# A change to a kernel

A Trainium2 kernel in Tile for eight cores. Each change is traced through the code before it is run; then its result is given, and at the end why.

## The inputs

From the reference program:

~~~python
D_MODEL = 1024
BATCH = 1
SEQ = 256
DEPTH = 2
GRID_W = 64
HEAD_DIM = 64
A_Q_HEADS = 8
A_KV_HEADS = 2
ROPE_THETA = 10000.0
Q_BLOCK = 128
B_HEADS = 4
WIN_R = 8
WIN_C = 16
C_HEADS = 4
CONV_K = 5
GDN_CHUNK = 64
N_EXPERTS = 32
N_GROUPS = 8
TOP_K = 2
D_EXPERT = 512
DN_ALPHA = (2 * DEPTH) ** 0.25
DN_BETA = (8 * DEPTH) ** -0.25
A_Q_W = A_Q_HEADS * HEAD_DIM
A_KV_W = A_KV_HEADS * HEAD_DIM
B_W = B_HEADS * HEAD_DIM
C_W = C_HEADS * HEAD_DIM
IN_SPLITS = (A_Q_W, A_KV_W, A_KV_W,
             B_W, B_W, B_W,
             C_W, C_W, C_W, C_W,
             C_HEADS, C_HEADS, C_HEADS, C_HEADS,
             3 * D_MODEL)
IN_VALUE_BLOCKS = (2, 5, 8)
D_IN = sum(IN_SPLITS)
kernel_name = "hybrid_gqa_natten_gdn_moe_deepnorm"
F32 = jnp.float32
~~~

The reference program's inputs, by name, type and shape, before any split over the cores:

~~~text
x: bfloat16 [1, 256, 1024]
ln0_g: bfloat16 [1024]
ln0_b: bfloat16 [1024]
w_in: bfloat16 [2, 1024, 5648]
q_norm_g: bfloat16 [2, 64]
k_norm_g: bfloat16 [2, 64]
na_rpb: bfloat16 [2, 4, 15, 31]
conv_w: bfloat16 [2, 5, 768]
A_log: bfloat16 [2, 2, 4]
dt_bias: bfloat16 [2, 2, 4]
gdn_norm_g: bfloat16 [2, 64]
w_branch_a: bfloat16 [2, 512, 1024]
w_branch_b: bfloat16 [2, 256, 1024]
w_branch_c: bfloat16 [2, 256, 1024]
w_out: bfloat16 [2, 1024, 1024]
ln1_g: bfloat16 [2, 1024]
ln1_b: bfloat16 [2, 1024]
w_router: bfloat16 [1024, 32]
router_bias: bfloat16 [32]
w1: bfloat16 [2, 32, 1024, 512]
w3: bfloat16 [2, 32, 1024, 512]
w2: bfloat16 [2, 32, 512, 1024]
ln2_g: bfloat16 [2, 1024]
ln2_b: bfloat16 [2, 1024]
~~~

## The kernel

This version passes the check below. Parts that the changes do not touch are left out, as marked.

~~~python
from contextlib import ExitStack
import numpy as np
import concourse.bass as bass
from concourse import mybir
F32 = mybir.dt.float32
F32R = mybir.dt.float32r
BF = mybir.dt.bfloat16
ACT = mybir.ActivationFunctionType
ALU = mybir.AluOpType
AX = mybir.AxisListType
MUL, ADD, SUB, MAX, MIN, EQ, GE, GT = (
    ALU.mult, ALU.add, ALU.subtract, ALU.max, ALU.min, ALU.is_equal, ALU.is_ge, ALU.is_gt,
)
ALPHA = 4.0 ** 0.25
NEG = -1.0e30
CAP = 64
GROUPS = [list(range(8))]
DUMP = None
NOSYNC = mybir.DependencyInfo(mybir.DependencyClass.NoSync, mybir.DependencyReason.DATA)
SYNC = mybir.DependencyInfo(mybir.DependencyClass.Sync, mybir.DependencyReason.DATA)
def input_shard_spec():
    all8 = ("core_a", "core_b", "hbm")
    return {
        "x": (None, all8, None),
        "na_rpb": (None, ("core_a", "core_b"), None, None),
        "A_log": (None, "hbm", ("core_a", "core_b")),
        "dt_bias": (None, "hbm", ("core_a", "core_b")),
        "w1": (None, all8, None, None),
        "w3": (None, all8, None, None),
        "w2": (None, all8, None, None),
    }
def _pack(c):
    offs, cols, o = {}, [], 0
    for k, v in c.items():
        v = np.asarray(v, np.float32)
        offs[k] = (o, v.shape[-1])
        o += v.shape[-1]
        cols.append(v)
    return offs, np.ascontiguousarray(np.concatenate(cols, -1))
# ... lines 40 to 110 left out
def kernel(tc, ins, outs):
    nc = tc.nc
    V, S, G, PE = nc.vector, nc.scalar, nc.gpsimd, nc.tensor
    dbg = {}
    with ExitStack() as st:
        cp = st.enter_context(tc.tile_pool(name="cp", bufs=1))
        wp = st.enter_context(tc.tile_pool(name="wp", bufs=1))
        ep = st.enter_context(tc.tile_pool(name="ep", bufs=8))
        wk = st.enter_context(tc.tile_pool(name="wk", bufs=1))
# ... lines 120 to 122 left out
        PB = {"mix": {"g": 3, "a": 2, "b": 1, "m": 2}, "moe": {"w": 4, "o": 2, "m": 2}}
        def PS(tag="m", dt=F32, kind=[None]):
            cnt[0] += 1
            return ppool[0].tile([128, 512 if dt != BF else 1024], dt, tag=tag, bufs=PB[phase[0]][tag], name=f"ps{tag}{cnt[0]}")
        phase = ["mix"]
        def T(shape, tag, dt=F32, pool=None):
            cnt[0] += 1
            return (pool or cur[0]).tile(shape, dt, tag=tag, name=f"{tag}_{cnt[0]}")
        def dump(n, ap):
            if DUMP is not None and (DUMP is True or n in DUMP):
                if ap.dtype == F32R:
                    ap = ap.bitcast(F32)
                d = nc.dram_tensor("dbg_" + n, list(ap.shape), ap.dtype)
                nc.sync.dma_start(out=d[:], in_=ap)
                dbg[n] = "dbg_" + n
        def mm(out, lhsT, rhs, start, stop, **kw):
            return PE.matmul(out, lhsT=lhsT, rhs=rhs, start=start, stop=stop, **kw)
        def f32(ap):
            return ap.bitcast(F32) if ap.dtype == F32R else ap
        gate = [None]
        def order(late, early):
            tc.add_manual_dep(late.ins, early.ins.name, NOSYNC, reason="order on one engine")
        def ldma(out, in_, eng=None):
            i = (eng or nc.sync).dma_start(out=out, in_=in_)
            if gate[0] is not None:
                tc.add_manual_dep(i.ins, gate[0].ins.name, SYNC, reason="load behind exchange")
            return i
# ... lines 150 to 156 left out
        def load_in(l):
            W = {}
# ... lines 159 to 198 left out
        def load_rpb(l, W):
            hk = T([64, 5, 64], "hk", BF, wp)
            rap = ins["na_rpb"][l, 0, bass.ds(podd * 2 + 4, 5), :]
            ldma(hk[:], bass.AP(rap.tensor, rap.offset - 48, [[1, 64], [31, 5], [1, 64]]))
            W["hk"] = hk
        def load_br(l):
            wbr = T([128, 8, 1024], "wbr", BF, wp)
            ldma(wbr[:, 0:4, :], ins["w_branch_a"][l].rearrange("(h p) n -> p h n", p=128))
            ldma(wbr[:, 4:6, :], ins["w_branch_b"][l].rearrange("(h p) n -> p h n", p=128))
            ldma(wbr[:, 6:8, :], ins["w_branch_c"][l].rearrange("(h p) n -> p h n", p=128))
            wo = T([128, 8, 1024], "wo", BF, wp)
            ldma(wo[:], ins["w_out"][l].rearrange("(k p) n -> p k n", p=128))
            return wbr, wo
        def load_ew(l, i):
            e, j = i // 3, i % 3
            if j < 2:
                a = T([128, 8, 512], "ew", BF, ep)
            else:
                a = T([128, 4, 1024], "ew", BF, ep)
            ldma(a[:], ins[("w1", "w3", "w2")[j]][l, e].rearrange("(k p) n -> p k n", p=128))
            return a
# ... lines 220 to 240 left out
        K = {}
# ... lines 242 to 254 left out
        lnp = {}
        def sigm3(src, dst, shape, tag, sl=slice(0, 128), lns=None, act=False, after=None):
            c = T([128] + shape[1:], tag)
            if act:
# ... lines 259 to 297 left out
        def hi_add(hs):
            def f(t, b):
                bb = b.unsqueeze(2).to_broadcast([128, 8, 32])
                V.tensor_tensor(hs[:, :, 0:32], t, bb, op=ADD)
                V.tensor_tensor(t, t, bb, op=ADD)
            return f
        def split(src, hs, eng=None):
            (V.tensor_copy if eng is None else eng)(hs[:, :, 0:32], src)
            return V.tensor_tensor(hs[:, :, 32:64], src, hs[:, :, 0:32], op=SUB)
        def exchange(pairs, src=None, **kw):
            if src is not None:
                pairs = [(pairs, src)]
            dsts = [d for d, _ in pairs]
            with tc.collective(replica_groups=GROUPS, shared_outs=dsts, sems=1) as cc:
                (recv,) = cc.sems
                inc = 0
                for d, s in pairs:
                    inc += cc.remote_dma_broadcast_einops(d, s, remote_sem=recv, **kw)
                cc.wait_inc(recv, inc, acquire=dsts)
        def open_ag():
            hag = T([128, 2, 8, 256], "hag", BF, wk)
            ces = ExitStack()
            cc = ces.enter_context(tc.collective(replica_groups=GROUPS, shared_outs=[hag[:]], sems=2))
            return hag, cc, ces
        def warm(src, n, tag="m"):
            ps = PS(tag)
            for _ in range(n):
                mm(ps[0:64, 0:src.shape[1]], src[:, 0:64], src, True, True)
# ... lines 326 to 374 left out
        def attend(scores, nt, va, tg, pt, rq=None):
            m = T([128, 2], "atm" + tg)
            V.tensor_reduce(m[:, 0:nt], scores, axis=AX.X, op=MAX, negate=True)
            P = T([128, nt, 256], "y2" + tg, F32R)
# ... lines 379 to 404 left out
            PT = T([128, nt * 256], "sA" + tg, F32R)
# ... lines 406 to 410 left out
        H = slice(64, 128)
        L = slice(0, 64)
# ... lines 413 to 415 left out
        for l in range(2):
            scope = ExitStack()
            phase[0] = "mix"
            cur[0] = scope.enter_context(tc.tile_pool(name=f"mix{l}", bufs=1, reuse_waits="tile"))
            ppool[0] = scope.enter_context(tc.tile_pool(name=f"pmix{l}", bufs=1, space=bass.MemoryType.PSUM, reuse_waits="tile"))
            W = Wn
            if l == 0:
                AG = open_ag()
# ... lines 424 to 444 left out
                def load_small():
                    for i, n in enumerate(("ln1_g", "ln1_b", "ln2_g", "ln2_b")):
                        ldma(vr1[16 * i:16 + 16 * i, :], ins[n].rearrange("l (k p) -> (l k) p", p=128))
                    ldma(wr[:], ins["w_router"].rearrange("(k p) n -> p k n", p=128))
                    ldma(rb[:], ins["router_bias"][:].partition_broadcast(128))
# ... lines 450 to 463 left out
            def zproj():
                pz = PS("m")
                for j in range(2):
                    for k in range(8):
                        mm(pz[:, j * 64:(j + 1) * 64], W["wz"][:, k, j * 128:(j + 1) * 128], hs[:, k, :], k == 0, k == 7)
                zv = T([128, 2, 32], "zv")
                V.tensor_reduce(zv[:], pz[:, 0:128].rearrange("p (h a t) -> p h t a", h=2, a=2), axis=AX.X, op=ADD)
                zs = T([128, 2, 32], "zs")
                sigm3(zv[:], zs[:], [128, 2, 32], "zc")
                V.tensor_tensor(zs[:], zs[:], zv[:], op=MUL)
                return zs
            if l:
                zs = zproj()
            def proj(out, w, c0, c1, after=None, nh=2):
                i = 0
                for hl in range(nh):
                    for k in range(8):
                        ins_ = mm(out, w[:, k, c0:c1], hag[:, hl, k, :], i == 0, i == 8 * nh - 1)
                        if after is not None and i == 4:
                            order(ins_, after)
                        i += 1
                return ins_
            pcv = PS("g")
            mark = proj(pcv[0:66, 0:256], W["wc"], 128, 194)
            pcq = PS("g")
            proj(pcq[:, 0:256], W["wc"], 0, 128)
            gate[0] = mark
            wbr, wo = load_br(l)
            EX = [load_ew(l, i) for i in range(4)]
            gate[0] = None
            xq = T([128, 2, 260], "xq", BF)
            xv = T([64, 260], "xv")
            G.memset(xq[:, :, 0:2], 0.0)
            G.memset(xq[:, :, 258:260], 0.0)
            G.memset(xv[:, 0:2], 0.0)
            G.memset(xv[:, 258:260], 0.0)
            with tc.high_priority():
                xg = T([128, 256], "xg")
                V.tensor_copy(xg[64:66, :], pcv[64:66, 0:256])
                S.copy(xv[:, 2:258], pcv[0:64, 0:256])
                pX = PS("a")
                for t in range(2):
                    mm(pX[:, 2 * t:2 * t + 2], xg[64:66, t * 128:(t + 1) * 128], K["ident"][64:66, 64:66], True, True)
                X2 = T([128, 2, 2], "X2")
                V.tensor_copy(X2[:], pX[:, 0:4].rearrange("p (t a) -> p t a", t=2))
                S.copy(xq[:, 0, 2:258], pcq[:, 0:256])
                V.tensor_tensor(xq[:, 1, 2:258], pcq[:, 0:256], xq[:, 0, 2:258], op=SUB)
            Yr = T([128, 8, 64], "Yr")
            YrC = T([128, 8, 32], "YrC")
            gr = T([128, 768], "wc", F32, wp)
            ces = ExitStack()
            cc = ces.enter_context(tc.collective(replica_groups=GROUPS, shared_outs=[Yr[:], YrC[:], gr[:]], sems=4))
            pqk = PS("m")
            for half in range(2):
                proj(pqk[:, half * 256:(half + 1) * 256], W["wq"], half * 128, (half + 1) * 128)
            Xa = T([128, 512], "Xa", F32)
            xac = S.copy(Xa[:], pqk[:])
            va = T([128, 2, 2, 128], "va", F32R)
            for tt in range(2):
                ps = PS("m")
                i = 0
                for hl in range(2):
                    for k in range(8):
                        mm(ps[:, 0:128], hag[:, hl, k, tt * 128:(tt + 1) * 128], W["wt"][:, k, :], i == 0, i == 15)
                        i += 1
                S.copy(va[:, :, tt, :].rearrange("p a (d c) -> p a d c", d=2),
                       ps[:, 0:128].rearrange("p (a c) -> p a c", a=2).unsqueeze(2).to_broadcast([128, 2, 2, 64]))
            hp = ExitStack()
            hp.enter_context(tc.high_priority())
            pyq = PS("g")
            for j in range(10):
                mm(pyq[:, 0:256], W["dq"][:, j % 5, :], xq[:, j // 5, j % 5:j % 5 + 256], j == 0, j == 9)
            sg1 = T([128, 256], "sg1")
            sigm3(pyq[:, 0:256], sg1[:], [128, 256], "sgc1")
            yq = T([128, 256], "yq")
            V.tensor_tensor(yq[:], pyq[:, 0:256], sg1[:], op=MUL)
            sq_ = T([128, 256], "sqq", F32R)
            S.activation(sq_[:], yq[:], ACT.Square)
            pn = PS("g")
            mm(pn[:, 0:256], blkr[:], sq_[:], True, True)
            S.activation(sg1[:], pn[:, 0:256], ACT.Ln, bias=K["e6"])
            S.activation(sg1[:], sg1[:], ACT.Exp, scale=-0.5, bias=K["lnq"])
            qkn = T([128, 256], "qkn", F32)
            V.tensor_tensor(qkn[:], yq[:], sg1[:], op=MUL)
            yc = T([64, 256], "yc")
            V.tensor_scalar(yc[:], xv[:, 0:256], W["cwq"][0:64, 1, 0:1], None, op0=MUL)
            for j in range(1, 5):
                V.scalar_tensor_tensor(yc[:], xv[:, j:j + 256], W["cwq"][0:64, 1, j:j + 1], yc[:], op0=MUL, op1=ADD)
            sg2 = T([64, 256], "sg2")
            sigm3(yc[:], sg2[:], [64, 256], "sgc2", slice(0, 64))
            yv = T([64, 256], "yv", F32)
            V.tensor_tensor(yv[:], yc[:], sg2[:], op=MUL)
            dump(f"qkn{l}", qkn[:]); dump(f"yv{l}", yv[:])
            V.tensor_scalar(X2[:, :, 1], X2[:, :, 1], W["dtb"][:], None, op0=ADD)
            la = T([128, 2, 2], "la")
            V.scalar_tensor_tensor(la[:], X2[:], -1.0, X2[:], op0=MUL, op1=MAX)
            S.activation(la[:], la[:], ACT.Exp, scale=-1.0)
            S.activation(la[:], la[:], ACT.Ln, bias=1.0)
            gl = T([128, 2, 2], "gl")
            V.scalar_tensor_tensor(gl[:, :, 0], X2[:, :, 1], 0.0, la[:, :, 1], op0=MAX, op1=ADD)
            V.tensor_scalar(gl[:, :, 0], gl[:, :, 0], W["nA"][:], None, op0=MUL)
            V.scalar_tensor_tensor(gl[:, :, 1], X2[:, :, 0], 0.0, la[:, :, 0], op0=MIN, op1=SUB)
            glh = T([128, 2, 2, 2], "glh", BF)
            V.tensor_copy(glh[:, 0], gl[:])
            V.tensor_tensor(glh[:, 1], gl[:], glh[:, 0], op=SUB)
            prow = PS("a")
            for t in range(2):
                o = t * 256
                for i in range(2):
                    mm(prow[:, o:o + 256], glh[:, i, t, 0:1].to_broadcast([128, 128]), ub2[:].rearrange("p a b -> p (a b)"), i == 0, False, skip_group_check=True)
                for i in range(2):
                    mm(prow[:, o:o + 128], glh[:, i, t, 1:2].to_broadcast([128, 128]), identb, False, i == 1, skip_group_check=True)
            rowv = prow[:].rearrange("p (t a c) -> p t a c", t=2, a=2)
            pc = PS("a")
            for i in range(2):
                mm(pc[:, 0:2], ub2[:, 0, :], glh[:, i, :, 0], i == 0, i == 1)
            for i in range(2):
                mm(pc[:, 2:4], blkb[:], glh[:, i, :, 0], i == 0, i == 1)
            for i in range(4):
                t = i % 2
                mm(pc[:, 4:8], glh[:, i // 2, t, 0:1].to_broadcast([128, 128]), smb[:, 4 * t:4 * t + 4], i == 0, i == 3)
            cc_ = T([128, 8], "cc")
            V.tensor_copy(cc_[:], pc[:, 0:8])
            gc, glast = cc_[:, 0:2], cc_[:, 2:4]
            cols = T([128, 5, 2], "cols")
            V.tensor_scalar(cols[:, 0, :], gc, -1.0, None, op0=MUL)
            V.tensor_tensor(cols[:, 1, :], gc, gl[:, :, 1], op=ADD)
            V.tensor_tensor(cols[:, 2, :], glast, gc, op=SUB)
            V.tensor_copy(cols[:, 3, :], gc)
            V.tensor_copy(cols[:, 4, :], gl[:, :, 1])
            ecol = T([128, 4, 2], "ecol")
            S.activation(ecol[:], cols[:, 1:5, :], ACT.Exp)
            beg, ekp, eg, bcol = ecol[:, 0, :], ecol[:, 1, :], ecol[:, 2, :], ecol[:, 3, :]
            egl = T([128, 4], "egl")
            S.activation(egl[:], cc_[:, 4:8], ACT.Exp)
            D = T([128, 2, 3, 128], "D")
            V.tensor_tensor(D[:, :, 0:2, :].rearrange("p t a c -> p t (a c)"), rowv.rearrange("p t a c -> p t (a c)"),
                            K["m2"].unsqueeze(1).to_broadcast([128, 2, 256]), op=ADD)
            V.scalar_tensor_tensor(D[:, :, 2, :], rowv[:, :, 1, :], -1.0, K["ms_lo"].unsqueeze(1).to_broadcast([128, 2, 128]), op0=MUL, op1=ADD)
            for t in range(2):
                S.activation(D[:, t, 0:2, :], D[:, t, 0:2, :], ACT.Exp, bias=cols[:, 0, t:t + 1])
                dex = S.activation(D[:, t, 2, :], D[:, t, 2, :], ACT.Exp, bias=cols[:, 1, t:t + 1])
            tc.add_manual_dep(xac.ins, dex.ins.name, NOSYNC, reason="keep the copy off the gate path")
            ek4 = T([128, 2, 4], "ek4")
            V.tensor_tensor(ek4[:], ekp.unsqueeze(2).to_broadcast([128, 2, 4]), K["smask"].rearrange("p (t s) -> p t s", t=2), op=MUL)
            dE = T([128, 2, 128], "dE", F32)
            for t in range(2):
                G.tensor_scalar(dE[:, t, :], K["ident"], eg[:, t:t + 1], None, op0=MUL)
            kn0 = T([64, 256], "kn0", F32)
            S.copy(kn0[:], qkn[H, :])
            pkk = PS("g")
            for t in range(2):
                cs = slice(t * 128, (t + 1) * 128)
                mm(pkk[:, cs], qkn[H, cs], qkn[H, cs], True, True)
            pt_ = PS("g")
            for t in range(2):
                mm(pt_[:, t * 128:(t + 1) * 128], qkn[:, t * 128:(t + 1) * 128], K["ident"], True, True)
            ptv = PS("g")
            for t in range(2):
                mm(ptv[:, t * 64:(t + 1) * 64], yv[:, t * 128:(t + 1) * 128], K["ident"][0:64, 0:64], True, True)
            kkv = pkk[:, 0:256].rearrange("p (t c) -> p t c", t=2)
            NM = T([128, 2, 2, 128], "NM2", F32)
            V.tensor_tensor(NM[:, :, 0, :], kkv, D[:, :, 0, :], op=MUL)
            V.tensor_tensor(NM[:, :, 1, :], kkv, D[:, :, 2, :], op=MUL)
            r = T([128, 2, 128], "rr", F32)
            kp = T([128, 2, 3, 64], "kp", F32)
            qn = T([128, 2, 128], "qn", F32)
            G.memset(qn[:, :, 64:128], 0.0)
            for t in range(2):
                qs, ks = pt_[:, t * 128:t * 128 + 64], pt_[:, t * 128 + 64:t * 128 + 128]
                S.activation(r[:, t, 0:64], ks, ACT.Copy, scale=beg[:, t:t + 1])
                S.activation(r[:, t, 64:128], ptv[:, t * 64:(t + 1) * 64], ACT.Copy, scale=bcol[:, t:t + 1])
            pqk2 = PS("g")
            for t in range(2):
                cs = slice(t * 128, (t + 1) * 128)
                mm(pqk2[:, cs], kn0[:, cs], qkn[L, cs], True, True)
            QKm = T([128, 2, 128], "QKm", F32)
            def late():
                for t in range(2):
                    qs, ks = pt_[:, t * 128:t * 128 + 64], pt_[:, t * 128 + 64:t * 128 + 128]
                    S.activation(qn[:, t, 0:64], qs, ACT.Copy, scale=-1.0)
                    V.tensor_tensor(kp[:, t], ks.unsqueeze(1).to_broadcast([128, 3, 64]),
                                    ek4[:, t, 0:3].unsqueeze(2).to_broadcast([128, 3, 64]), op=MUL)
                V.tensor_tensor(QKm[:], pqk2[:, 0:256].rearrange("p (t c) -> p t c", t=2), D[:, :, 1, :], op=MUL)
            rf = f32(r[:])
            for lev in range(6):
                NMp = NM
                if lev < 5:
                    pq = PS("g")
                    for t in range(2):
                        mm(pq[:, t * 256:t * 256 + 128], NMp[:, t, 1, :], NMp[:, t, 0, :], True, True)
                    if lev < 4:
                        for t in range(2):
                            mm(pq[:, t * 256 + 128:t * 256 + 256], NMp[:, t, 0, :], NMp[:, t, 1, :], True, True)
                    NM = T([128, 2, 2, 128], f"NM{(lev + 1) % 2}", F32R)
                    pqv = pq[:].rearrange("p (t a c) -> p t a c", t=2, a=2)
                    V.tensor_copy(NM[:, :, 0, :], pqv[:, :, 0, :])
                    if lev < 4:
                        S.copy(NM[:, :, 1, :], pqv[:, :, 1, :])
                pa = PS("g")
                for t in range(2):
                    mm(pa[:, t * 128:(t + 1) * 128], f32(NMp[:, t, 0, :]), r[:, t, :], True, True)
                V.tensor_tensor(r[:], rf, pa[:, 0:256].rearrange("p (t c) -> p t c", t=2), op=SUB if lev == 0 else ADD)
                if lev == 0:
                    late()
            dump(f"r{l}", r[:])
            po = PS("g")
            for t in range(2):
                mm(po[:, t * 128:(t + 1) * 128], qn[:, t, :], dE[:, t, :], t == 0, False, skip_group_check=True)
            pS0 = PS("b")
            for t in range(2):
                b0 = mm(pS0[0:64, 0:64], f32(kp[:, t, 0, :]), f32(r[:, t, 64:128]), t == 0, t == 1)
            pA = PS("g")
            for t in range(2):
                mm(pA[:, 64:192], r[:, t, :], kp[:, t, 1:3].rearrange("p s c -> p (s c)"), t == 0, t == 1)
            pS = PS("g")
            for s_ in (1, 2):
                for t in range(2):
                    mm(pS[0:64, s_ * 64:(s_ + 1) * 64], f32(kp[:, t, s_, :]), f32(r[:, t, 64:128]), s_ == 1 and t == 0, False, skip_group_check=True)
            St = T([64, 3, 3, 64], "St")
            AT = T([64, 2, 64], "AT")
            V.tensor_copy(St[:, 0, 0, :], pS0[0:64, 0:64])
            for s_ in (1, 2):
                V.scalar_tensor_tensor(AT[:, s_ - 1, :], K["ident"][0:64, 0:64], egl[0:64, s_:s_ + 1], pA[0:64, s_ * 64:(s_ + 1) * 64], op0=MUL, op1=SUB)
            for s_ in (1, 2):
                psl = pS[0:64, s_ * 64:(s_ + 1) * 64]
                mm(psl, AT[:, s_ - 1, :], St[:, s_ - 1, 0, :], False, True, skip_group_check=True)
                if s_ == 1:
                    V.tensor_copy(St[:, 1, 0, :], psl)
            nfg = K["nfg"][0:64, :].unsqueeze(2).to_broadcast([64, 2, 64])
            V.tensor_tensor(St[:, 2, 1:3, :], psl.unsqueeze(1).to_broadcast([64, 2, 64]), nfg, op=MUL)
            for s_ in range(2):
                G.tensor_tensor(St[:, s_, 1:3, :], St[:, s_, 0:1, :].to_broadcast([64, 2, 64]), nfg, op=MUL)
            for t in range(2):
                mm(po[:, t * 128:(t + 1) * 128], r[:, t, :], QKm[:, t, :], False, False, skip_group_check=True)
            QE = T([64, 256], "QE")
            S.copy(QE[:], po[0:64, 0:256])
            n_ = 0
            for c, s_, j in ((1, 0, 1), (2, 0, 2), (2, 1, 1), (1, 1, 2), (0, 2, 2), (3, 2, 1)):
                n_ += 1
                mm(po[H, c * 64:(c + 1) * 64], St[:, s_, j, :], QE[:, c * 64:(c + 1) * 64], False, n_ == 6, skip_group_check=True)
            YC = T([128, 8, 32], "Y")
            poc = po[H, 0:256].rearrange("p (s t) -> p s t", s=8)
            S.activation(YC[L], poc, ACT.Copy, scale=K["mC"][L, :])
            V.tensor_scalar(YC[H], poc, K["mC"][H, :], None, op0=MUL)
            hp.close()
            if l == 0:
                prep2(0, W)
            dump(f"Xa{l}", Xa[:])
            YAB = T([128, 8, 64], "YAB")
            bq = T([128, 128], "bq")
            bq0 = T([128, 128], "xg")
            V.tensor_scalar(bq0[H], f32(Xa[H, 0:128]), K["f0"][H, :], None, op0=MUL)
            V.scalar_tensor_tensor(bq[H], f32(Xa[H, 128:256]), K["f1"][H, :], bq0[H], op0=MUL, op1=ADD)
            pS2 = PS("b")
            mm(pS2[:, 0:256], bq[H], Xa[H, 256:512], True, True)
            sB = T([128, 256], "sg1")
            V.scalar_tensor_tensor(sB[:, 0:256], pS2[:, 0:256], 0.125,
                                   W["bias"][:].rearrange("p a b -> p (a b)"), op0=MUL, op1=ADD)
            py, _ = attend(sB[:, 0:256].unsqueeze(1), 1, va[:, 1], "b", "b")
            for i in range(2):
                V.tensor_scalar(YAB[:, 4 * i:4 * i + 4, 32:64], py[:, 0:128].rearrange("p (s t) -> p s t", s=4), K[f"mB{i}"], None, op0=MUL)
            sA = T([64, 512], "sA", F32R)
            S.activation(sA[:], f32(Xa[0:64, :]), ACT.Square)
            pn = PS("a")
            mm(pn[:, 0:256], blkr[0:64, :], sA[:, 256:512], True, True)
            for t in range(2):
                mm(pn[:, 256 + 2 * t:258 + 2 * t], sA[:, t * 128:(t + 1) * 128], blkr[0:64, 0:2], True, True)
            sI = T([64, 256], "sgc2")
            S.activation(sI[:], pn[0:64, 0:256], ACT.Ln, bias=K["e6"][0:64, :], scale=1.0 / 64)
            S.activation(sI[:], sI[:], ACT.Exp, scale=-0.5)
            rq = T([128, 2], "rq")
            S.activation(rq[:], pn[:, 256:260].rearrange("p (a b) -> p a b", b=2)[:, :, 0], ACT.Ln, bias=K["e6"], scale=1.0 / 64)
            S.activation(rq[:], rq[:], ACT.Exp, scale=-0.5)
            y0 = [T([64, 256], "sqq"), T([64, 256], "yc")]
            y1 = T([64, 512], "y1")
            y2 = T([64, 2, 256], "y2")
            V.stream_shuffle(y2[:].rearrange("p a b -> p (a b)"), Xa[0:64, :], [(i + 16) % 32 for i in range(32)])
            for i in (1, 0):
                G.tensor_tensor(y0[i][:], f32(Xa[0:64, i * 256:(i + 1) * 256]), W["cosg"][:, i * 256:(i + 1) * 256], op=MUL)
            for i in (1, 0):
                V.tensor_tensor(y2[:, i, :], y2[:, i, :], W["sing"][:, i * 256:(i + 1) * 256], op=MUL)
            for i in (1, 0):
                ysl = slice(i * 256, (i + 1) * 256)
                V.tensor_tensor(y0[1][:] if i else y1[:, ysl], y0[i][:], y2[:, i, :], op=ADD)
                if i:
                    V.tensor_tensor(y1[:, ysl], y0[1][:], sI[:], op=MUL)
            dump(f"qkA{l}", y1[:])
            pS_ = PS("a")
            for t in range(2):
                mm(pS_[:, t * 256:(t + 1) * 256], y1[:, t * 128:(t + 1) * 128], y1[:, 256:512], True, True)
            py, lastA = attend(pS_[:].rearrange("p (t k) -> p t k", t=2), 2, va[:, 0], "", "a", rq)
            V.tensor_scalar(YAB[:, :, 0:32], py[:, 0:256].rearrange("p (s t) -> p s t", s=8), K["mA"], None, op0=MUL)
            dump(f"YAB{l}", YAB[:])
            dump(f"YC{l}", YC[:])
            if l == 0:
                ps = PS("m", BF)
                PE.transpose(ps[:, 0:64], vr1[:, :], identb[0:64, 0:64])
                vt1 = T([128, 64], "vt1", F32, cp)
                V.tensor_copy(vt1[:], ps[:, 0:64])
                for i in range(2):
                    lnp[f"1{i}"] = (vt1[:, 8 * i:8 * i + 8], vt1[:, 16 + 8 * i:24 + 8 * i])
                    lnp[f"2{i}"] = (vt1[:, 32 + 8 * i:40 + 8 * i], vt1[:, 48 + 8 * i:56 + 8 * i])
                zs = zproj()
            V.tensor_scalar(zs[:], zs[:], W["gg"][:], None, op0=MUL)
            gt = T([128, 8, 64], "gt")
            gt2 = T([128, 8, 32], "xg")
            def gates(b, after=None, act_after=None):
                pg = PS("m")
                proj(pg[:, 0:256], W["wg"], b * 128, (b + 1) * 128, after, 2 - l)
                return sigm3(pg[:, 0:256].rearrange("p (s t) -> p s t", s=8), gt[:, :, b * 32:(b + 1) * 32] if b < 2 else gt2[:], [128, 8, 32], "gc", lns=K["lna"], act=True, after=act_after)
            s1, s2, s3, s4 = cc.sems
            a2a = "R p S f -> S p R f"
            grA = gr[:, 0:512].rearrange("p (r f) -> p r f", r=8)
            grB = gr[:, 512:768].rearrange("p (r f) -> p r f", r=8)
            n1 = cc.remote_dma_broadcast_einops(Yr[:], YAB[:], remote_sem=s1, rearrange=a2a)
            n2 = cc.remote_dma_broadcast_einops(YrC[:], YC[:], remote_sem=s2, rearrange=a2a)
            gates(0, b0)
            gates(1)
            n3 = cc.remote_dma_broadcast_einops(grA, gt[:], remote_sem=s3, rearrange=a2a)
            if l:
                gate[0] = gates(2)
                n4 = cc.remote_dma_broadcast_einops(grB, gt2[:], remote_sem=s4, rearrange=a2a)
                warm(YAB[:].rearrange("p a b -> p (a b)"), 2)
            cc.wait_inc(s1, n1, acquire=[Yr[:]])
            cc.wait_inc(s2, n2, acquire=[YrC[:]])
            ys = T([128, 8, 64], "qkn", BF)
            ya = T([128, 6, 32], "xq")
            Yp = Yr[:].rearrange("p (j q) f -> p j q f", q=2)
            V.tensor_tensor(ya[:, 0:4], Yp[:, :, 0, 0:32], Yp[:, :, 1, 0:32], op=ADD)
            V.tensor_reduce(ya[:, 4:6], Yr[:, :, 32:64].rearrange("p (j q) t -> p j t q", q=4), axis=AX.X, op=ADD)
            split(ya[:], ys[:, 0:6])
            with tc.high_priority():
                oc = T([128, 2, 32], "oc")
                V.tensor_reduce(oc[:], YrC[:].rearrange("p (j q) t -> p j t q", q=4), axis=AX.X, op=ADD)
                o2 = T([128, 2, 32], "o2", F32R)
                V.tensor_tensor(o2[:], oc[:], oc[:], op=MUL)
                pn = PS("g")
                mm(pn[:, 0:64], blkr[:], o2[:].rearrange("p a b -> p (a b)"), True, True)
                o3 = T([128, 2, 32], "o3")
                S.activation(o3[:], pn[:, 0:64].rearrange("p (a b) -> p a b", a=2), ACT.Ln, bias=K["e6"], scale=1.0 / 64)
                o3e = S.activation(o3[:], o3[:], ACT.Exp, scale=-0.5)
                ocz = T([128, 2, 32], "ocz")
                V.tensor_tensor(ocz[:], oc[:], zs[:], op=MUL)
            if l == 0:
                gate[0] = gates(2, act_after=o3e)
                n4 = cc.remote_dma_broadcast_einops(grB, gt2[:], remote_sem=s4, rearrange=a2a)
            cc.wait_inc(s3, n3, acquire=[grA])
            cc.wait_inc(s4, n4, acquire=[grB])
            ces.close()
            EX += [load_ew(l, i) for i in range(4, 8)]
            gate[0] = None
            pbr = [PS("a"), PS("a")]
            def branches(hf):
                p_ = pbr[hf]
                for b, (lo, hi) in enumerate(((0, 4), (4, 6))):
                    for dt in range(4):
                        d_ = (hf * 4 + dt) * 128
                        for s_ in range(lo, hi):
                            for hl in range(2):
                                mm(p_[:, b * 128 + dt * 32:b * 128 + (dt + 1) * 32], wbr[:, s_, d_:d_ + 128], ys[:, s_, hl * 32:hl * 32 + 32],
                                        s_ == lo and hl == 0, s_ == hi - 1 and hl == 1)
            branches(0)
            with tc.high_priority():
                V.tensor_tensor(ocz[:], ocz[:], o3[:], op=MUL)
                split(ocz[:], ys[:, 6:8])
                dump(f"ys{l}", ys[:])
                pbc = [PS("g"), PS("g")]
                def branch_c(hf):
                    for dt in range(4):
                        for s_ in (6, 7):
                            d_ = (hf * 4 + dt) * 128
                            mm(pbc[hf][:, dt * 64:(dt + 1) * 64], wbr[:, s_, d_:d_ + 128], ys[:, s_, :], s_ == 6, s_ == 7)
                branch_c(0)
            branches(1)
            branch_c(1)
            warm(ys[:].rearrange("p a b -> p (a b)"), 4 if l == 0 else 2)
            ms = []
            for hf in range(2):
                ks = slice(hf * 4, hf * 4 + 4)
                ab = T([128, 2, 4, 32], ("sg1", "yq")[hf])
                bc = T([128, 4, 32], ("xv", "sg2")[hf])
                m_ = T([128, 4, 64], f"sgc{hf + 1}", BF)
                with tc.high_priority():
                    abm = V.tensor_tensor(ab[:], pbr[hf][:, 0:256].rearrange("p (b k t) -> p b k t", b=2, k=4),
                                    grA[:, ks, :].rearrange("p k (b t) -> p b k t", b=2), op=MUL)
                    V.tensor_tensor(ab[:, 0], ab[:, 0], ab[:, 1], op=ADD)
                    V.tensor_reduce(bc[:], pbc[hf][:, 0:256].rearrange("p (k a t) -> p k t a", k=4, a=2), axis=AX.X, op=ADD)
                    V.tensor_tensor(bc[:], bc[:], grB[:, ks, :], op=MUL)
                    V.tensor_tensor(bc[:], bc[:], ab[:, 0], op=ADD)
                    if hf:
                        order(abm, spl)
                    spl = split(bc[:], m_, S.copy)
                ms.append(m_)
            pw = [PS("g"), PS("m")]
            for hf in range(2):
                for dt in range(4):
                    mm(pw[hf][:, dt * 64:(dt + 1) * 64], identb, hs[:, hf * 4 + dt, :], dt == 0, False, skip_group_check=True)
            for kh in range(2):
                for dt in range(8):
                    for k in range(4):
                        mm(pw[dt // 4][:, (dt % 4) * 64:(dt % 4 + 1) * 64], wo[:, kh * 4 + k, dt * 128:(dt + 1) * 128], ms[kh][:, k, :],
                           False, kh == 1 and k == 3 and dt % 4 == 3, skip_group_check=True)
            zz = T([128, 8, 32], "zz", F32, wk)
            for hf in range(2):
                V.tensor_reduce(zz[:, hf * 4:hf * 4 + 4], pw[hf][:, 0:256].rearrange("p (k a t) -> p k t a", k=4, a=2), axis=AX.X, op=ADD)
            h1 = T([128, 8, 32], "h1", F32, wk)
            ln_d(zz, lnp[f"1{l}"], h1[:], "g", K["e5h"])
            dump(f"h1{l}", h1[:])
            scope.close()
            phase[0] = "moe"
            cur[0] = scope.enter_context(tc.tile_pool(name=f"moe{l}", bufs=1, reuse_waits="tile"))
            ppool[0] = scope.enter_context(tc.tile_pool(name=f"pmoe{l}", bufs=1, space=bass.MemoryType.PSUM, reuse_waits="tile"))
            h1a = T([128, 2, 2048], "h1a", BF)
            cA = T([128, 2, 36], "cA")
            ces = ExitStack()
            cc = ces.enter_context(tc.collective(replica_groups=GROUPS, shared_outs=[h1a[:], cA[:]], sems=3))
            h1s = T([128, 8, 64], "h1s", BF)
            split(h1[:], h1s)
            pl = PS()
            i = 0
            for hl in range(2):
# ... lines 886 to 919 left out
            NH = 2 if l == 0 else 1
# ... lines 921 to 941 left out
            pk = PS()
            mark = mm(pk[:, 0:2], ustrb, gmA[:, :, bass.ds(pid_pe, 1)].rearrange("p q o -> p (q o)"), True, False, skip_group_check=True)
            mm(pk[:, 1:2], onesb[:], gmA[:, 0, bass.ds(pid_pe, 1)], False, True, skip_group_check=True)
            rk = T([128, 2], "rk")
            V.tensor_copy(rk[:], pk[:, 0:2])
# ... lines 947 to 958 left out
            YD = F32 if l == 0 else BF
# ... lines 960 to 963 left out
            HR = 64 * NH
            cm = T([128, 2, 4], "cm")
            def chunk(c, first):
# ... lines 967 to 989 left out
                def up_mm(e):
                    pa_, pb_ = PS("w"), PS("w")
                    for w_, p_ in ((EX[3 * e], pa_), (EX[3 * e + 1], pb_)):
                        for f in range(4):
                            for k in range(8):
                                for hl in range(NH):
                                    mm(p_[:, f * 64:(f + 1) * 64], w_[:, k, f * 128:(f + 1) * 128], xsel[:, k, hl, :],
                                       k == 0 and hl == 0, k == 7 and hl == NH - 1)
                    return pa_, pb_
# ... lines 999 to 1015 left out
                def down(e):
                    for n in range(2):
                        for f in range(4):
                            mm(po2[n][0:HR, :], hds[e][:, f].rearrange("p a b -> p (a b)"), EX[3 * e + 2][:, f, n * 512:(n + 1) * 512],
                               e == 0 and f == 0, e == 3 and f == 3)
# ... lines 1021 to 1036 left out
                PT = T([128, 8, 2, 16], "PT2", BF)
# ... lines 1038 to 1051 left out
                for d2 in range(4):
                    pz_ = PS("w")
                    for dd in range(2):
                        dt = d2 * 2 + dd
                        mm(pz_[:, dd * 256:(dd + 1) * 256], yh[0:HR, dt * 128:(dt + 1) * 128], PTf[0:HR], True, NH == 1)
                        if NH == 2:
                            mm(pz_[:, dd * 256:(dd + 1) * 256], yl[:, dt * 128:(dt + 1) * 128], PTf, False, True)
                    dst = ysend[:, d2 // 2, :, d2 % 2 * 2:d2 % 2 * 2 + 2, :].rearrange("p s d t -> p d s t")
                    src = pz_[:].rearrange("p (d s t) -> p d s t", d=2, s=8)
# ... lines 1061 to 1069 left out
            with tc.If(nreg > CAP):
                EX[:] = [load_ew(l, i) for i in range(12)]
                chunk(1, False)
                with tc.If(nreg > 2 * CAP):
                    EX[:] = [load_ew(l, i) for i in range(12)]
                    chunk(2, False)
                    with tc.If(nreg > 3 * CAP):
                        EX[:] = [load_ew(l, i) for i in range(12)]
                        chunk(3, False)
            s12 = cc.sems
            ns = [cc.remote_dma_broadcast_einops(yr[:, i], ysend[:, i].rearrange("p s d t -> p s (d t)"), remote_sem=s12[i],
# ... lines 1081 to 1084 left out
            if l == 0:
                AG = open_ag()
# ... lines 1087 to 1105 left out
                def last(t, b):
                    for i in range(2):
                        ks = slice(4 * i, 4 * i + 4)
                        V.tensor_tensor(hbs[i][:], t[:, ks], b[:, ks].unsqueeze(2).to_broadcast([128, 4, 32]), op=ADD)
# ... lines 1110 to 1131 left out
~~~

## The check

Each version is built for the chip and then run in the instruction-level simulator with its race detector on. The run must end, and the outputs must be finite and agree with the reference within bounds. A version can fail by a data race, a semaphore race, a deadlock, NaN or inf, wrong values, a read of memory that it has not written, or a refusal by the build. The simulator fills memory that was never written with NaN and refuses most reads of bytes that still belong to an earlier tile. Tile gives a tile its slot at its first write; tiles of one tag take their slots in the order in which the code first writes them, while other ready work may be reordered; a deadlock over slots is found when the kernel is built. The race detector takes semaphore waits and drains, with what follows from them, as order. Queue order serves between TensorE's matmuls and transposes, except in the row-tile case below; on another engine it does not order a compute instruction's write after an earlier compute instruction's read, whatever the distance. It also counts as data races, when nothing orders them, two engines on one PSUM bank and 32-partition quadrant, reads included; two matmuls from different row tiles of one tiling mode into one bank and quadrant; and two Pool instructions in which different Q7 cores both read or both write the same 16 partitions, the cores being counted from each operand's start partition. A wait on an engine's compute instruction covers its earlier compute instructions. Most reads of SBUF or PSUM bytes last written under another tensor's name are refused, padding included.

## Change 1, to the kernel above

~~~diff
--- before.py
+++ after.py
@@ -670,19 +670,18 @@
             po = PS("g")
             for t in range(2):
                 mm(po[:, t * 128:(t + 1) * 128], qn[:, t, :], dE[:, t, :], t == 0, False, skip_group_check=True)
-            pS0 = PS("b")
-            for t in range(2):
-                b0 = mm(pS0[0:64, 0:64], f32(kp[:, t, 0, :]), f32(r[:, t, 64:128]), t == 0, t == 1)
             pA = PS("g")
             for t in range(2):
-                mm(pA[:, 64:192], r[:, t, :], kp[:, t, 1:3].rearrange("p s c -> p (s c)"), t == 0, t == 1)
+                mm(pA[:, 64:192], r[:, t, :], kp[:, t, 1:3].rearrange("p s c -> p (s c)"), t == 0, False, skip_group_check=True)
+            for t in range(2):
+                b0 = mm(pA[0:64, 0:64], f32(kp[:, t, 0, :]), f32(r[:, t, 64:128]), False, t == 1, skip_group_check=True)
             pS = PS("g")
             for s_ in (1, 2):
                 for t in range(2):
                     mm(pS[0:64, s_ * 64:(s_ + 1) * 64], f32(kp[:, t, s_, :]), f32(r[:, t, 64:128]), s_ == 1 and t == 0, False, skip_group_check=True)
             St = T([64, 3, 3, 64], "St")
             AT = T([64, 2, 64], "AT")
-            V.tensor_copy(St[:, 0, 0, :], pS0[0:64, 0:64])
+            V.tensor_copy(St[:, 0, 0, :], pA[0:64, 0:64])
             for s_ in (1, 2):
                 V.scalar_tensor_tensor(AT[:, s_ - 1, :], K["ident"][0:64, 0:64], egl[0:64, s_:s_ + 1], pA[0:64, s_ * 64:(s_ + 1) * 64], op0=MUL, op1=SUB)
             for s_ in (1, 2):
~~~

### Trace

1. The diff, in order.
   - Removed: tile `pS0 = PS("b")` and its two matmuls into `pS0[0:64, 0:64]`.
   - `pA` (tag "g", one 2 KiB bank, fp32): the two matmuls to `pA[:, 64:192]` change their stop from `t == 1` to False and gain `skip_group_check=True`.
   - Added after them: two matmuls into `pA[0:64, 0:64]` with start False and stop at `t == 1`; `b0` now names these.
   - `V.tensor_copy(St[:, 0, 0, :], ...)` reads `pA[0:64, 0:64]` instead of `pS0`.
   - No semaphore or SBUF tile is altered.

2. Written bits, run by hand. Main t=0: lhsT `r[:, 0, :]` is [128, 128] and rhs is [128, 128], so partitions 0-127 and columns 64-191 are written with start True. The Trainium skill's PSUM page says a first matmul clears the bits over the whole bank in the quadrants it writes, here all four, and then sets those of its own columns. Main t=1 finds columns 64-191 set and adds. Small t=0 goes to partitions 0-63, columns 0-63: those bits were cleared by main t=0 and no matmul has set them since, so it overwrites. Small t=1 finds them set and adds. The sum is kp0^T r over both t, which is what `pS0` held.

3. Does any later start clear a half-finished group? The only start True in this bank is main t=0, issued before every other write. The small pair uses start False throughout, so the partial sums of columns 64-191 keep their bits and data. The two groups use disjoint columns, as the page's idiom demands.

4. Could the small pair be placed ahead of main t=0 on TensorE? The order matters, because the columns do not overlap while the clear covers the bank. Both pairs need the final `r` from level 5 and `kp` from `late()`, where one instruction per t writes all three `kp[:, t]` blocks. Neither is ready earlier, and the code order puts main first. Tile's dependencies are kept per bank, and two TensorE instructions get queue order. `pS` depends on the same ordering: `s_ == 1 and t == 0` starts the bank, then s_=2 writes other columns with start False. The suspicion closes on those bank-level dependencies.

5. Row tiles: both pairs contract over all 128 partitions, so each uses the full row span. No two different row tiles meet in the bank, and queue order serves between these matmuls.

6. Bank conflict with VectorE: the two `scalar_tensor_tensor` reads of `pA[0:64, 64:128]` and `pA[0:64, 128:192]` could formerly begin after main t=1. Now the small pair may still be writing quadrants 0 and 1 of that bank. Tile serializes a same-bank pair on two engines within one tensor, so these reads wait for the small t=1 matmul, which precedes them in the code. The copy into `St` also reads those columns and waits for the same matmul. No TensorE write to `pA` follows these reads, so no reverse pair exists.

7. Is a read of columns 64-191 without a stop flag harmful? The PSUM page states that the last flag has no observable effect. In this kernel `S.copy(QE[:], po[0:64, 0:256])` reads `po` after only stop-False writes under `skip_group_check=True`. The group check is switched off on all four matmuls here.

8. Never-written bytes: `pA[64:128, 0:64]` and columns 192-511 remain unwritten. Reads are `pA[0:64, 0:64]` and the two 64-column slices on 0:64, all written under `pA`.

9. Operand legality: outputs start at partition 0, the copy and each `scalar_tensor_tensor` take one PSUM input, and [64, 64] fp32 is 256 bytes per partition inside one bank. Operand dtypes are those of the removed matmuls.

10. Slots. Tag "g" has 3 slots; `po`, `pA`, `pS` are first written in the same order as before, with no new "g" tile. `pA` frees after its VectorE reads, none of which awaits another "g" tile: the copy needs only `pA`, the others `pA`, `egl`, `K["ident"]`. Tag "b" loses a user, so `pS2` simply no longer waits for `pS0`; its operands come from `Xa`. No cycle arises.

11. `gates(0, b0)` calls `order(ins_, after)`: a NOSYNC edge from a later TensorE matmul to `b0`. `b0` is still an earlier TensorE instruction and does not depend on the gates, so the edge stays acyclic. The interior of `attend` and `prep2` is partly left out; the printed lines give them no link to `pS0`.

12. Forecast: no fault found. The riskiest new access is small t=0 with start False into `pA[0:64, 0:64]`; it is closed by the `t == 0` start on `pA[:, 64:192]`, which clears that bank's bits in quadrants 0 and 1 just before. A pass is expected.

Verdict before the run: it passes the check (chance of passing: 92 in 100).

### Result

The version passed the check.

## Why change 1 passed

A near version read memory that it had not written, or went out of bounds:

~~~text
concourse.bass_interp.WorkerFailure: Worker process crashed during simulation: 1 (exit code 1), 2 (exit code 1), 3 (exit code 1), 4 (exit code 1), 5 (exit code 1), 6 (exit code 1), 7 (exit code 1), 8 (exit code 1)
Worker 1 raised RuntimeError: Attempt to read data for psum tensor psg116_593 (id: 32) accessed memory that's potentially conflicting with
- psg113_582 (line 126, id: 29)
(The other workers' errors are in this exception's `raised`, and on stderr.)
~~~

From that version to this one:

~~~diff
--- before.py
+++ after.py
@@ -673,7 +673,7 @@
             pA = PS("g")
             for t in range(2):
-                b0 = mm(pA[0:64, 0:64], f32(kp[:, t, 0, :]), f32(r[:, t, 64:128]), t == 0, False, skip_group_check=True)
-            for t in range(2):
-                mm(pA[:, 64:192], r[:, t, :], kp[:, t, 1:3].rearrange("p s c -> p (s c)"), False, t == 1, skip_group_check=True)
+                mm(pA[:, 64:192], r[:, t, :], kp[:, t, 1:3].rearrange("p s c -> p (s c)"), t == 0, False, skip_group_check=True)
+            for t in range(2):
+                b0 = mm(pA[0:64, 0:64], f32(kp[:, t, 0, :]), f32(r[:, t, 64:128]), False, t == 1, skip_group_check=True)
             pS = PS("g")
             for s_ in (1, 2):
~~~

The easiest place to break is the accumulation state of `pA`. Its two products share one bank but cover different partitions: the wide one, `pA[:, 64:192]`, spans 128 partitions, while the small one, `pA[0:64, 0:64]`, spans 64.

The deciding rule is on the Trainium skill's PSUM page: a starting matmul clears written bits over the whole bank, but only in the quadrants it writes. Here the wide pair carries `t == 0` and clears all four quadrants. The small pair then finds columns 0-63 clear, overwrites at t=0 and adds at t=1.

In the near version the small pair held the only start, which clears quadrants 0 and 1. The wide pair, without a start, still met old bits in partitions 64-127. A level's `pa` writes `pa[:, t * 128:(t + 1) * 128]` on every partition with a start for each t; the t=1 start clears the bits of t=0, so an earlier tenant leaves columns 128-255 set. The wide pair meets those bits in columns 128-191. An accumulation there reads that tenant's bytes, which the message reports as `psg116_593` conflicting with `psg113_582`.

These are `pA` and the level-4 `pa`, three "g" tiles earlier in a tag of three slots: the gap of three fits. `pS` after the level-5 `pa` has the same gap, but its own start clears both quadrants that it writes, and its lines are the same in the version that passed. The two versions differ only in the order of the two pairs and in which pair carries the start and the stop. The stale sums would sit in rows 64-127 of columns 128-191, which nobody reads; not run on a chip.

The trace in hindsight. The forecast was right. Step 2 decided it: the wide start covers all four quadrants, and the small pair overwrites, then adds, on columns 0-63. Step 3 completes it, since no later start clears the open sums. Step 4 holds: two TensorE instructions on one bank of one tile get queue order only, in which the wide pair goes first. In step 6 the copy into `St` reads columns 0-63, not the columns of the other two reads; its wait is stated rightly. The near version's message confirms that the partition span of the starting matmul is what mattered, which step 2 stated only in passing. The result settles, for the simulator, the doubts of steps 4, 6 and 10 on order, bank sharing and slots. Step 11 set aside the left-out interiors of `attend` and `prep2`; nothing turned on them.

To carry over. When two accumulation groups are merged into one PSUM bank with a single start, check that the first-issued matmul carrying it writes every 32-partition quadrant that the later non-starting matmuls write, and that their columns are disjoint.
